# A change to a kernel

A Trainium2 kernel in Tile. Each change is traced through the code before it is run; then its result is given, and at the end why.

## The inputs

From the reference program:

~~~python
D_MODEL = 1024
BATCH = 1
SEQ = 256
DEPTH = 2
CHUNK = 64
Q_BLOCK = 128
NORM_EPS = 1e-6
POOL_WIDTH = D_MODEL // 4
POOL_GROUPS = 4
POOL_GROUP_DIM = POOL_WIDTH // POOL_GROUPS
POOL_WINDOWS = (2, 4, 8, 16)
CONV_WIDTH = D_MODEL // 4
CONV_K = 3
SGU_WIDTH = D_MODEL // 4
SGU_GROUPS = 4
SGU_GROUP_DIM = SGU_WIDTH // SGU_GROUPS
SGU_SEG = 128
DIFF_HEADS = 4
DIFF_QK_DIM = 64
DIFF_V_DIM = 2 * DIFF_QK_DIM
ATTN_WIDTH = DIFF_HEADS * DIFF_V_DIM
REL_BUCKETS = 32
REL_MAX_DIST = 128
N_SOFTMAX_MAPS = 2 * DIFF_HEADS
N_BRANCH = 4
D_FF = 2816
N_EXPERTS = 8
TOP_K = 2
D_FF_EXPERT = 3584
N_DENSE = (DEPTH + 1) // 2
N_MOE = DEPTH // 2
OFF_POOL = 0
OFF_CONV = OFF_POOL + POOL_WIDTH
OFF_SGU = OFF_CONV + 3 * CONV_WIDTH
OFF_ATTN = OFF_SGU + 2 * SGU_WIDTH
OFF_GATE = OFF_ATTN + 3 * ATTN_WIDTH
IN_COLS = OFF_GATE + N_BRANCH * D_MODEL
kernel_name = "hybrid_pool_conv_sgu_diffattn_moe"
~~~

The reference program's inputs, by name, type and shape:

~~~text
x: float32 [1, 256, 1024]
rel_bias: float32 [32, 8]
norm1_g: float32 [2, 1024]
w_in: float32 [2, 1024, 7168]
pool_w: float32 [2, 4, 64, 64]
pool_scale: float32 [2, 256]
conv_w: float32 [2, 3, 256]
sgu_ln_g: float32 [2, 256]
sgu_w: float32 [2, 4, 128, 128]
sgu_b: float32 [2, 4, 128]
q_norm_g: float32 [2, 64]
k_norm_g: float32 [2, 64]
diff_lambda: float32 [2, 4, 64]
subln_g: float32 [2, 128]
w_branch_pool: float32 [2, 256, 1024]
w_branch_conv: float32 [2, 256, 1024]
w_branch_sgu: float32 [2, 256, 1024]
w_branch_attn: float32 [2, 512, 1024]
w_out: float32 [2, 1024, 1024]
norm2_g: float32 [2, 1024]
ffn_w_gate_up: float32 [1, 1024, 5632]
ffn_w_down: float32 [1, 2816, 1024]
router_w: float32 [1, 1024, 8]
moe_w_gate_up: float32 [1, 8, 1024, 7168]
moe_w_down: float32 [1, 8, 3584, 1024]
~~~

## The kernel

This version passes the check below. Parts that the changes do not touch are left out, as marked.

~~~python
import math
from contextlib import ExitStack
import numpy as np
import concourse.bass as bass
import concourse.tile as tile
from concourse import mybir
from concourse._compat import with_exitstack
F32 = mybir.dt.float32
F32R = mybir.dt.float32r
I32 = mybir.dt.int32
U32 = mybir.dt.uint32
AF = mybir.ActivationFunctionType
OP = mybir.AluOpType
AX = mybir.AxisListType
S = 256
D = 1024
KT = 8
HEADS = 4
OFF_POOL, OFF_CONV, OFF_SGU, OFF_ATTN, OFF_GATE = 0, 256, 1024, 1536, 3072
IN_COLS = 7168
D_FF = 2816
FE = 3584
NE = 8
EPS = 1e-6
NEG = -1e30
RAW_BUFS = 8
AHEAD = 4
HL_BUFS = 6
@with_exitstack
def trunk(ctx: ExitStack, tc: tile.TileContext, x, rel_bias, norm1_g, w_in, pool_w, pool_scale,
          conv_w, sgu_ln_g, sgu_w, sgu_b, q_norm_g, k_norm_g, diff_lambda, subln_g,
          w_branch_pool, w_branch_conv, w_branch_sgu, w_branch_attn, w_out, norm2_g,
          ffn_w_gate_up, ffn_w_down, router_w, moe_w_gate_up, moe_w_down,
          c_bucket, c_count, out):
    nc = tc.nc
    mm = nc.tensor.matmul
    V = nc.vector
    A = nc.scalar
    const = ctx.enter_context(tc.tile_pool(name="const", bufs=1))
    rawp = ctx.enter_context(tc.tile_pool(name="raw", bufs=RAW_BUFS))
    hlp = ctx.enter_context(tc.tile_pool(name="hl", bufs=HL_BUFS))
    psm = ctx.enter_context(tc.tile_pool(name="psm", bufs=4, space=bass.MemoryType.PSUM))
    dram = ctx.enter_context(tc.tile_pool(name="scratch", bufs=1, space=bass.MemoryType.DRAM))
    ctx.enter_context(tc.manual_schedule())
    def cols(w, c0):
        return (w[:, c0:c0 + 256].rearrange("(k p) c -> p k c", p=128), (8, 256))
    def rows(w, r0):
        return (w[r0:r0 + 256, :].rearrange("(k p) c -> p k c", p=128), (2, 1024))
    def wide(w, half, c0):
        return (w[half * 512:half * 512 + 512, c0:c0 + 512].rearrange("(k p) c -> p k c", p=128), (4, 512))
    blocks = []
    for l in range(2):
        def gates(b):
            return [cols(w_in[l], OFF_GATE + b * D + 256 * i) for i in range(4)]
        def projection(w):
            return [rows(w[l], 256 * i) for i in range(w.shape[1] // 256)]
        blocks += [cols(w_in[l], OFF_ATTN + 256 * i) for i in range(6)]
        blocks += [cols(w_in[l], OFF_POOL + 256 * i) for i in range(4)]
        blocks += projection(w_branch_pool) + gates(0)
        blocks += [cols(w_in[l], OFF_SGU + 256 * i) for i in range(2)]
        blocks += projection(w_branch_conv) + gates(1)
        blocks += projection(w_branch_sgu) + gates(2)
        blocks += projection(w_branch_attn) + gates(3)
        blocks += projection(w_out)
        if l == 0:
            n = D_FF // 256
            for j in range(n + 1):
                if j < n:
                    blocks += [cols(ffn_w_gate_up[0], 256 * j), cols(ffn_w_gate_up[0], D_FF + 256 * j)]
                if j:
                    blocks += [rows(ffn_w_down[0], 256 * (j - 1))]
    GE = FE // 512
    NG = NE * GE
    def expert_blocks():
        for i in range(NG + 1):
            if i < NG:
                e, j = divmod(i, GE)
                for c0 in (512 * j, FE + 512 * j):
                    blocks.extend([wide(moe_w_gate_up[0, e], 0, c0), wide(moe_w_gate_up[0, e], 1, c0)])
            if i:
                e, j = divmod(i - 1, GE)
                blocks.extend([rows(moe_w_down[0, e], 512 * j), rows(moe_w_down[0, e], 512 * j + 256)])
    expert_blocks()
    pos = {"prep": 0, "use": 0}
    ready = {}
    raw = {}
    fetched = set()
    def fetch(u):
        i, half = divmod(u, 2)
        if u in fetched:
            return
        src, (a, c) = blocks[i]
        hs = slice(half * a // 2, (half + 1) * a // 2)
        if half == 0:
            raw[i] = rawp.tile([128, a, c], F32, tag="raw", name="raw")
        if i < 2 or i >= len(blocks) - 4:
            fetched.add(u)
            nc.sync.dma_start(raw[i][:, hs], src[:, hs])
        else:
            fetched.update((u, u + 1))
            nc.sync.dma_start(raw[i], src)
    def prep(u):
        fetch(u)
        i, half = divmod(u, 2)
        a, c = blocks[i][1]
        t = raw[i][:, half * a // 2:(half + 1) * a // 2]
        h = hlp.tile([128, a // 2, c], F32R, tag="h", name="wh")
        lo = hlp.tile([128, a // 2, c], F32R, tag="l", name="wl")
        A.copy(h, t)
        V.tensor_sub(lo, t, h.bitcast(F32))
        ready[u] = (h, lo)
    def prep_to(u):
        while pos["prep"] <= u:
            prep(pos["prep"])
            pos["prep"] += 1
    def nxt():
        u = pos["use"]
        pos["use"] += 1
        prep_to(min(u + AHEAD, 2 * len(blocks) - 1))
        return ready.pop(u)
    def mm3(o, lh, ll, rh, rl, start, stop):
        mm(o, lh, rh, start=start, stop=False, skip_group_check=True)
        mm(o, lh, rl, start=False, stop=False, skip_group_check=True)
        mm(o, ll, rh, start=False, stop=stop, skip_group_check=True)
    loaded = {"set": None}
    TANH_SETS = ("exp_and_others", "gelu_and_others", "silu_and_others")
    def act_set(*names):
        if loaded["set"] not in names:
            A.preload_act_table_set(names[0])
            loaded["set"] = names[0]
    LN_EXP = "natural_log_exp_and_others"
    psa = {}
    def bank(tag="mm"):
        return (psm if tag == "mm" else psa["p"]).tile([128, 512], F32, tag=tag, name=tag)
    vrow = const.tile([128, 128], F32, name="vrow")
    nc.gpsimd.memset(vrow, 0.0)
    A.dma_start(vrow[0:16], norm1_g.rearrange("l (k p) -> (l k) p", p=128))
    act_set(LN_EXP)
    def vector_rows():
        A.dma_start(vrow[16:32], norm2_g.rearrange("l (k p) -> (l k) p", p=128))
        A.dma_start(vrow[32:36], pool_scale.rearrange("l (k p) -> (l k) p", p=128))
        A.dma_start(vrow[36:48], conv_w.rearrange("l j (k p) -> (l j k) p", p=128))
        A.dma_start(vrow[48:50], subln_g)
        for h in range(2):
            A.dma_start(vrow[50:52, h * 64:h * 64 + 64], q_norm_g)
            A.dma_start(vrow[52:54, h * 64:h * 64 + 64], k_norm_g)
    jp = const.tile([128, 128], F32, name="jp")
    nc.gpsimd.iota(jp, pattern=[[1, 128]], base=0, channel_multiplier=-1,
                   allow_small_or_imprecise_dtypes=True)
    ident = const.tile([128, 128], F32, name="ident")
    V.tensor_scalar(ident, jp, 0.0, None, op0=OP.is_equal)
    ones = const.tile([128, 128], F32, name="ones")
    V.memset(ones, 1.0)
    hT = const.tile([128, KT, S], F32, tag="h", name="hT")
    cv = const.tile([128, 128], F32, name="cv")
    g2c = cv[:, 24:32]
    dense = ExitStack()
    dw = dense.enter_context(tc.tile_pool(name="dense", bufs=1))
    psa["p"] = dense.enter_context(tc.tile_pool(name="psa", bufs=4, space=bass.MemoryType.PSUM))
    xt = dw.tile([128, 2, D], F32, tag="merged", name="xt")
    x2 = x[0].rearrange("(i p) d -> p i d", p=128)
    for i in range(2):
        nc.sync.dma_start(xt[:, :, i * 512:i * 512 + 512], x2[:, :, i * 512:i * 512 + 512])
        fetch(i)
    oneh = dw.tile([32, 384], F32, tag="at", name="oneh")
    nc.gpsimd.dma_start(oneh, c_bucket)
    rbt = dw.tile([32, 8], F32, name="rbt")
    nc.gpsimd.dma_start(rbt, rel_bias)
    flip = dw.tile([128, 128], F32, name="flip")
    jq = dw.tile([128, 128], F32, tag="e", name="jq")
    nc.gpsimd.iota(jq, pattern=[[1, 128]], base=-127, channel_multiplier=1,
                   allow_small_or_imprecise_dtypes=True)
    V.tensor_scalar(flip, jq, 0.0, None, op0=OP.is_equal)
    pair = const.tile([128, 2], F32, name="pair")
    V.memset(pair, 0.0)
    V.memset(pair[0:64, 0:1], 1.0)
    V.memset(pair[64:128, 1:2], 1.0)
    count = const.tile([128, 2, 16], F32, name="count")
    xh = const.tile([128, KT, S], F32R, tag="xh", name="xh")
    xl = const.tile([128, KT, S], F32R, tag="xl", name="xl")
    rb = dw.tile([128, S], F32, name="rb")
    def bc2(t):
        return t[:, None, :].to_broadcast([128, 2, S])
    def v2(ps):
        return ps.rearrange("p (n t) -> p n t", n=2)
    def newton(r, r0, v, t):
        V.scalar_tensor_tensor(t, v, -0.5, r0, op0=OP.mult, op1=OP.mult)
        V.tensor_mul(t, t, r0)
        V.scalar_tensor_tensor(r, t, 1.5, r0, op0=OP.add, op1=OP.mult)
    def rs_begin(name, ss, n, r2=None):
        shape = list(ss.shape)
        v = dw.tile(shape, F32, tag=f"rs_{name}_v", name=f"rs_{name}_v")
        y = dw.tile(shape, F32, tag=f"rs_{name}_y", name=f"rs_{name}_y")
        t = dw.tile(shape, F32, tag=f"rs_{name}_t", name=f"rs_{name}_t")
        r = dw.tile(shape, F32, tag=f"rs_{name}_r", name=f"rs_{name}_r")
        if r2 is None:
            V.tensor_scalar(v, ss, 1.0 / n, EPS, op0=OP.mult, op1=OP.add)
        else:
            V.tensor_mul(v, ss, r2)
            V.tensor_scalar(v, v, 1.0 / n, EPS, op0=OP.mult, op1=OP.add)
        act_set(LN_EXP)
        A.activation(y, v, AF.Ln)
        A.activation(y, y, AF.Exp, scale=-0.5)
        return r, y, v, t
    def rs_end(rs):
        newton(*rs)
        return rs[0]
    def work(i, pad=0):
        return dw.tile([128, 2, S + pad], F32, tag=f"w{i}", name=f"w{i}")
    sqs = {}
    def norm_in(b, g):
        for k in (2 * b, 2 * b + 1):
            A.activation(xh[:, k], hT[:, k], AF.Copy, scale=g[:, k:k + 1])
            V.scalar_tensor_tensor(xl[:, k], hT[:, k], g[:, k:k + 1], xh[:, k].bitcast(F32),
                                   op0=OP.mult, op1=OP.subtract)
    def norm_sq():
        for b in range(4):
            sqs[b] = work(b)
            A.activation(sqs[b], hT[:, 2 * b:2 * b + 2], AF.Square)
            if b % 2:
                V.tensor_add(sqs[b], sqs[b], sqs[b - 1])
        V.tensor_add(sqs[3], sqs[3], sqs[1])
    nr = {}
    def norm_a():
        ps = bank()
        for i in range(2):
            for n in range(2):
                mm(ps[:, i:i + 1], sqs[3][:, n, i * 128:i * 128 + 128], ones[:, 0:1], start=(n == 0), stop=(n == 1))
        nr["rs"] = rs_begin("n", ps[:, 0:2], D)
        nr["tok"] = rs_end(nr["rs"])
    def norm_b():
        ps = bank()
        for i in range(2):
            nc.tensor.transpose(ps[:, i * 128:i * 128 + 128], nr["tok"][:, i:i + 1].to_broadcast([128, 128]), ident)
        V.tensor_copy(rb, ps[:, 0:S])
    def cm_block(ps):
        for half in range(2):
            h, lo = nxt()
            for kk in range(4):
                k = half * 4 + kk
                for n in range(2):
                    c = slice(n * 128, n * 128 + 128)
                    mm3(ps[:, n * S:n * S + S], h[:, kk, c], lo[:, kk, c], xh[:, k], xl[:, k],
                        k == 0 and n == 0, k == KT - 1)
    def tm_block(ps):
        for half in range(2):
            h, lo = nxt()
            for kk in range(4):
                k = half * 4 + kk
                for i in range(2):
                    t = slice(i * 128, i * 128 + 128)
                    mm3(ps[:, i * S:i * S + S], xh[:, k, t], xl[:, k, t], h[:, kk], lo[:, kk],
                        k == 0 and i == 0, k == KT - 1)
    def row_block(accs, yh, yl, k0, first, last, hook=None):
        def part(b, k, w):
            for n in range(2):
                c = slice((2 * b + n) * 128, (2 * b + n + 1) * 128)
                mm3(accs[b][:, n * S:n * S + S], w[0][:, 0, c], w[1][:, 0, c], yh[:, k0 + k], yl[:, k0 + k],
                    first and n == 0 and k == 0, last and k == 1)
        w = [nxt(), nxt()]
        for b in range(4):
            for k in range(2):
                part(b, k, w[k])
            if hook:
                hook(b)
    xin = {}
    def x_flip(b):
        ps = xin[b] = bank("ac")
        for n in range(2):
            for i in range(2):
                nc.tensor.transpose(ps[:, n * S + i * 128:n * S + i * 128 + 128],
                                    xt[:, i, (2 * b + n) * 128:(2 * b + n + 1) * 128], ident)
    def x_split(b):
        for n in range(2):
            k = 2 * b + n
            src = xin[b][:, n * S:n * S + S]
            A.activation(xh[:, k], src, AF.Copy, scale=cv[:, k:k + 1])
            V.scalar_tensor_tensor(xl[:, k], src, cv[:, k:k + 1], xh[:, k].bitcast(F32),
                                   op0=OP.mult, op1=OP.subtract)
    def x_keep(b):
        A.copy(hT[:, 2 * b:2 * b + 2], v2(xin[b]))
    x_flip(0)
    ps = bank()
    nc.tensor.transpose(ps[:, 0:16], vrow[0:16], ident[0:16, 0:16])
    V.tensor_copy(cv[:, 0:16], ps[:, 0:16])
    vector_rows()
    x_flip(1)
    x_split(0)
    x_split(1)
    prep_to(0)
    x_flip(2)
    x_flip(3)
    bias = dw.tile([128, 8, 256], F32, name="bias")
    ps = bank()
    mm(ps[0:8, :384], rbt, oneh, start=True, stop=True)
    vb = dw.tile([8, 384], F32, tag="e", name="vb")
    A.copy(vb, ps[0:8, :384])
    relb = dram.tile([8, 384], F32, name="relb")
    nc.gpsimd.dma_start(relb, vb)
    x_split(2)
    x_split(3)
    prep_to(1)
    for b in range(4):
        x_keep(b)
    nc.gpsimd.dma_start(count, c_count)
    def bias_rows():
        t = dw.tile([128, 8, 256], F32, tag="merged", name="brev")
        nc.gpsimd.dma_start(t, bass.AP(tensor=relb.tensor, offset=relb.offset, ap=[[1, 128], [384, 8], [1, 256]]))
        return t
    def place_bias(p):
        def f():
            ps = bank()
            mm(ps, flip, brev["t"][:, 2 * p:2 * p + 2].rearrange("p m k -> p (m k)"), start=True, stop=True)
            A.copy(bias[:, 2 * p:2 * p + 2], ps.rearrange("p (m k) -> p m k", m=2))
            nc.gpsimd.memset(bias[0:64, 2 * p:2 * p + 2, 192:256], NEG)
        return f
    brev = {}
    def vector_columns():
        ps = bank()
        nc.tensor.transpose(ps[:, 0:128], vrow, ident)
        V.tensor_copy(cv[:, 16:128], ps[:, 16:128])
    def token_mix(l, done):
# ... lines 323 to 327 left out
        def loads():
            dl = dw.tile([128, 4, 64], F32, tag="g1", name="dl")
            nc.gpsimd.dma_start(dl, bass.AP(tensor=diff_lambda.tensor, offset=diff_lambda.offset + l * 256,
                                            ap=[[0, 128], [64, 4], [1, 64]]))
            sw = dw.tile([128, 4, 128], F32, tag="g0", name="sw")
            nc.gpsimd.dma_start(sw, sgu_w[l].rearrange("g p q -> p g q"))
            pw = dw.tile([128, 2, 128], F32, tag="at", name="pw")
            nc.gpsimd.memset(pw, 0.0)
            lg = dw.tile([128, 256], F32, name="lg")
            sb = dw.tile([128, 2, 128], F32, name="sb")
            for s in range(2):
                h = slice(s * 64, s * 64 + 64)
                nc.gpsimd.dma_start(pw[h, :, h], pool_w[l, s:4:2].rearrange("t c d -> c t d"))
                nc.gpsimd.dma_start(sb[h], bass.AP(tensor=sgu_b.tensor, offset=sgu_b.offset + (l * 4 + s) * 128,
                                                   ap=[[0, 64], [256, 2], [1, 128]]))
            nc.gpsimd.dma_start(lg, bass.AP(tensor=sgu_ln_g.tensor, offset=sgu_ln_g.offset + l * 256,
                                            ap=[[0, 128], [1, 256]]))
            small.update(pw=pw, sw=sw, lg=lg, sb=sb, dl=dl)
        def gains():
            qg = dw.tile([128, 1], F32, name="qg")
            V.tensor_scalar(qg, cv[:, 50 + l:51 + l], 0.125, None, op0=OP.mult)
            sg = dw.tile([128, 1], F32, name="sg")
            V.tensor_scalar(sg, cv[:, 48 + l:49 + l], 1.0 - lam_init, None, op0=OP.mult)
            small.update(qg=qg, sg=sg)
        def lam_value():
            dl = small["dl"]
            pr = dw.tile([128, 2, 64], F32, tag="ysh", name="dlp")
            sm = dw.tile([128, 2], F32, name="dls")
            lam = dw.tile([128, 1], F32, name="lam")
            V.tensor_mul(pr, dl[:, 0:4:2], dl[:, 1:4:2])
            V.tensor_reduce(sm, pr, axis=AX.X, op=OP.add)
            act_set(LN_EXP, "exp_and_others")
            A.activation(sm, sm, AF.Exp)
            V.scalar_tensor_tensor(lam, sm[:, 0:1], lam_init, sm[:, 1:2], op0=OP.add, op1=OP.subtract)
            small.update(lam=lam)
        def sgu_weights():
            ps = bank()
            for g in range(4):
                nc.tensor.transpose(ps[:, g * 128:g * 128 + 128], small["sw"][:, g], ident)
            wt = dw.tile([128, 4, 128], F32, name="wt")
            V.tensor_copy(wt, ps.rearrange("p (g q) -> p g q", g=4))
            nc.gpsimd.affine_select(wt, wt, pattern=[[0, 4], [1, 128]], compare_op=OP.is_ge, fill=0.0,
                                    base=0, channel_multiplier=-1)
            small["wt"] = wt
        qk = [dw.tile([128, 4, S], F32, tag=n, name=n) for n in ("q", "k")]
        va = dw.tile([128, 2, 512], F32, name="va")
        qsq = {}
        def qk_evac(b):
            def f(ps):
                A.copy(qk[b // 2][:, 2 * (b % 2):2 * (b % 2) + 2], v2(ps))
                qsq[b] = work(b)
                A.activation(qsq[b], v2(ps), AF.Square)
            return f
        def qk_ss(w):
            def f():
                ps = bank()
                for t in range(4):
                    for i in range(2):
                        mm(ps[:, i * 8 + 2 * t:i * 8 + 2 * t + 2],
                           qsq[2 * w + t // 2][:, t % 2, i * 128:i * 128 + 128], pair, start=True, stop=True)
                r2 = dw.tile([128, 2], F32, name="r2")
                V.tensor_mul(r2, nr["tok"], nr["tok"])
                qsq["rs", w] = rs_begin("q", ps[:, 0:16].rearrange("p (i g) -> p i g", i=2), 64,
                                        r2[:, :, None].to_broadcast([128, 2, 8]))
            return f
        def qk_r(w):
            def f():
                r = rs_end(qsq["rs", w])
                V.tensor_mul(r, r, nr["tok"][:, :, None].to_broadcast([128, 2, 8]))
                x = qsq["r", w] = dw.tile([128, 2, 8, 64], F32, tag="ot", name="rx")
                for i in range(2):
                    A.copy(x[:, i], r[:, i, :, None].to_broadcast([128, 8, 64]))
            return f
        def qk_norm(w):
            def f():
                g = small["qg"] if w == 0 else cv[:, 52 + l:53 + l]
                r = qsq["r", w]
                for b in (2 * w, 2 * w + 1):
                    ps = bank()
                    for n in range(2):
                        t = 2 * (b - 2 * w) + n
                        for i in range(2):
                            nc.tensor.transpose(ps[:, n * S + i * 128:n * S + i * 128 + 128],
                                                r[:, i, 2 * t:2 * t + 2].rearrange("p g c -> p (g c)"), ident)
                    t = qk[w][:, 2 * (b % 2):2 * (b % 2) + 2]
                    V.scalar_tensor_tensor(t, t, g, v2(ps), op0=OP.mult, op1=OP.mult)
            return f
        def va_evac(b):
            def f(ps):
                for i in range(2):
                    A.activation(va[:, i, b * 256:b * 256 + 256], ps[:, i * S:i * S + S], AF.Copy,
                                 scale=nr["tok"][:, i:i + 1])
            return f
        att = {}
        halves = ((0, 256), (256, 384))
        def att_s(h, m):
            def f():
                if m == 0:
                    att[h] = (dw.tile([128, 2, 384], F32, tag="e", name="e"),
                              dw.tile([128, 2, 2], F32, tag="mx", name="mx", bufs=2),
                              dw.tile([128, 2, 2], F32, tag="sm", name="sm", bufs=2))
# ... lines 429 to 441 left out
        def att_d(h):
            def f():
                e, mx, sm = att[h]
                V.reciprocal(sm, sm)
                V.tensor_scalar(sm[:, 1], sm[:, 1], small["lam"], None, op0=OP.mult)
                for i, (a, z) in enumerate(halves):
                    V.tensor_scalar(e[:, 1, a:z], e[:, 1, a:z], sm[:, 1, i:i + 1], None, op0=OP.mult)
                for i, (a, z) in enumerate(halves):
                    V.scalar_tensor_tensor(e[:, 0, a:z], e[:, 0, a:z], sm[:, 0, i:i + 1], e[:, 1, a:z],
                                           op0=OP.mult, op1=OP.subtract)
                att[h] = e
            return f
        def att_t(h):
            def f():
                e = att[h]
                ps = bank()
                for j, c in enumerate((256, 0, 128)):
                    nc.tensor.transpose(ps[:, j * 128:j * 128 + 128], e[:, 0, c:c + 128], ident)
                at = dw.tile([128, 384], F32, tag="at", name="at")
                A.copy(at, ps[:, :384])
                att[h] = at
            return f
        def att_o(h):
            def f():
                if h == 0:
                    att["o"] = dw.tile([128, 4, S], F32, tag="ot", name="ot")
# ... lines 468 to 478 left out
        def att_ss(p):
            def f():
                ps = bank()
                for a in range(2):
                    for i in range(2):
                        mm(ps[:, 2 * a + i:2 * a + i + 1], att["sq"][:, a, i * 128:i * 128 + 128], ones[:, 0:1],
                           start=True, stop=True)
                att["rs"] = rs_begin("o", ps[:, 0:4], 128)
            return f
        def att_r():
            att["r"] = rs_end(att["rs"])
        def att_n(p):
            def f():
                ps = bank()
                for a in range(2):
                    for i in range(2):
                        nc.tensor.transpose(ps[:, a * S + i * 128:a * S + i * 128 + 128],
                                            att["r"][:, 2 * a + i:2 * a + i + 1].to_broadcast([128, 128]), ident)
                o = att["o"][:, 2 * p:2 * p + 2]
                V.scalar_tensor_tensor(o, o, small["sg"], v2(ps), op0=OP.mult, op1=OP.mult)
            return f
        def att_split(p):
            def f():
                if p == 0:
                    att["y"] = [dw.tile([128, 4, S], F32R, tag=n, name="yd" + n) for n in ("q", "k")]
                yd, ydl = att["y"]
                o, h = att["o"][:, 2 * p:2 * p + 2], yd[:, 2 * p:2 * p + 2]
                A.copy(h, o)
                V.tensor_sub(ydl[:, 2 * p:2 * p + 2], o, h.bitcast(F32))
            return f
        w = {}
        ys = {}
        def split(key, src):
            ys[key] = (dw.tile([128, 2, S], F32R, tag="ysh", name="ysh"),
                       dw.tile([128, 2, S], F32R, tag="ysl", name="ysl"))
            A.copy(ys[key][0], src)
            V.tensor_sub(ys[key][1], src, ys[key][0].bitcast(F32))
        def pool_evac(ps):
            for i, n in enumerate(("pa", "p2", "p4")):
                w[n] = work(i, 16)
                nc.gpsimd.memset(w[n][:, :, 0:16], 0.0)
            V.tensor_mul(w["pa"][:, :, 16:], v2(ps), bc2(rb))
        def pool_sums():
            e = 16 + S
            lo, hi = slice(0, 64), slice(64, 128)
            pa, p2, p4 = w["pa"], w["p2"], w["p4"]
            pd = w["pd"] = work(3)
            def take(part, t, src, win):
                V.tensor_mul(pd[part, t, 0:16], src[part, t, 16:32], count[part, t])
                V.scalar_tensor_tensor(pd[part, t, 16:], src[part, t, 32:], 1.0 / win, pa[part, t, 32:],
                                       op0=OP.mult, op1=OP.subtract)
# ... lines 530 to 536 left out
            take(hi, 1, p4, 16)
            V.tensor_sub(pd[:, :, 0:16], pd[:, :, 0:16], pa[:, :, 16:32])
        def pool_mix():
            ps = bank()
            for t in range(2):
                mm(ps[:, t * S:t * S + S], small["pw"][:, t], w["pd"][:, t], start=True, stop=True)
            for t in range(2):
                A.activation(w["pd"][:, t], ps[:, t * S:t * S + S], AF.Copy, scale=psc[:, t:t + 1])
        def conv_b(ps):
            w["cb"] = work(0)
            V.tensor_mul(w["cb"], v2(ps), bc2(rb))
        def conv_c(ps):
            w["cc"] = work(1)
            V.tensor_mul(w["cc"], v2(ps), bc2(rb))
        def conv_h(ps):
            cz = w["cz"] = work(2, 16)
            nc.gpsimd.memset(cz[:, :, 0:2], 0.0)
            V.tensor_mul(cz[:, :, 2:2 + S], v2(ps), bc2(rb))
            V.tensor_mul(cz[:, :, 2:2 + S], cz[:, :, 2:2 + S], w["cc"])
        def conv_mix():
            cc, cz = w["cc"], w["cz"]
            for t in range(2):
                V.tensor_scalar(cc[:, t], cz[:, t, 0:S], cw[:, t:t + 1], None, op0=OP.mult)
                V.scalar_tensor_tensor(cc[:, t], cz[:, t, 1:S + 1], cw[:, 2 + t:3 + t], cc[:, t],
                                       op0=OP.mult, op1=OP.add)
                V.scalar_tensor_tensor(cc[:, t], cz[:, t, 2:S + 2], cw[:, 4 + t:5 + t], cc[:, t],
                                       op0=OP.mult, op1=OP.add)
            V.tensor_mul(cc, cc, w["cb"])
        vs = dw.tile([128, 4, 2], F32, name="vs")
        def u_evac(ps):
            u = w["u"] = work(0)
            V.tensor_mul(u, v2(ps), bc2(rb))
            act_set("gelu_and_others")
            A.activation(u, u, AF.Gelu)
        def v_evac(ps):
            vn = w["vn"] = work(1)
            act_set("gelu_and_others")
            for i in range(2):
                A.activation(vn[:, i], ps[:, i * S:i * S + S], AF.Gelu, scale=nr["tok"][:, i:i + 1],
                             accum_out=vs[:, 0, i:i + 1])
        def v_norm():
            vn = w["vn"]
            V.tensor_scalar(vs[:, 0], vs[:, 0], 1.0 / 256, None, op0=OP.mult)
            s = work(2)
            for i in range(2):
                V.tensor_scalar(vn[:, i], vn[:, i], vs[:, 0, i:i + 1], None, op0=OP.subtract)
                A.activation(s[:, i], vn[:, i], AF.Square, accum_out=vs[:, 1, i:i + 1])
        def v_rs():
            w["rs"] = rs_begin("v", vs[:, 1], 256)
        def v_scale():
            vn, r = w["vn"], rs_end(w["rs"])
            for i in range(2):
                V.scalar_tensor_tensor(vn[:, i], vn[:, i], r[:, i:i + 1], small["lg"],
                                       op0=OP.mult, op1=OP.mult)
        def sgu_mix():
            vn, u = w["vn"], w["u"]
            ps = bank()
            for t in range(2):
                for s in range(2):
                    g = 2 * t + s
                    for n in range(2):
                        mm(ps[s * 64:s * 64 + 64, t * S + n * 128:t * S + n * 128 + 128],
                           vn[:, n, g * 64:g * 64 + 64], small["wt"][:, g], start=True, stop=True)
            sv = work(2)
            for t in range(2):
                V.tensor_add(sv[:, t].rearrange("p (n q) -> p n q", n=2),
# ... lines 603 to 605 left out
        acc = {}
        def project(yh, yl, n):
            acc["p"] = [bank("ac") for _ in range(4)]
            for j in range(n):
                row_block(acc["p"], yh, yl, 2 * j, j == 0, j == n - 1)
        def gate_evac(b, j):
            def f(ps):
                if b == 0 and j == 0:
                    acc["m"] = dw.tile([128, KT, S], F32, tag="merged", name="merged")
                g = acc["g"] = dw.tile([128, 2, S], F32, tag=f"g{j % 2}", name="gate")
                V.tensor_mul(g, v2(ps), bc2(rb))
                act_set(*TANH_SETS)
                A.activation(g, g, AF.Tanh, scale=0.5)
            return f
        def gate_merge(b, j):
            g = acc["g"]
            m = acc["m"][:, 2 * j:2 * j + 2]
            if b == 0:
                V.scalar_tensor_tensor(m, g, 1.0, v2(acc["p"][j]), op0=OP.add, op1=OP.mult)
            else:
                V.scalar_tensor_tensor(g, g, 1.0, v2(acc["p"][j]), op0=OP.add, op1=OP.mult)
                V.tensor_add(m, m, g)
        def merged_split(j):
            m = acc["m"][:, 2 * j:2 * j + 2]
            A.copy(xh[:, 2 * j:2 * j + 2], m)
            V.tensor_sub(xl[:, 2 * j:2 * j + 2], m, xh[:, 2 * j:2 * j + 2].bitcast(F32))
        side = {}
        def at(i, *fs):
            side.setdefault(i, []).extend(fs)
        at(2, qk_ss(0))
        at(3, qk_r(0))
        at(3, *((vector_columns, gains) if l == 0 else (gains,)))
        at(4, qk_norm(0), qk_ss(1))
        at(5, qk_r(1))
        at(7, lam_value)
        at(8, sgu_weights)
        at(6, qk_norm(1), pool_sums)
        at(8, pool_mix)
        at(9, lambda: split("a", w["pd"]))
        at(10, conv_mix)
        at(11, lambda: split("b", w["cc"]))
        at(16, v_norm)
        at(17, v_rs)
        at(18, v_scale)
        at(19, sgu_mix)
        at(20, lambda: split("c", w["u"]))
        if l == 0:
            for p in range(4):
# ... lines 654 to 657 left out
            at(i + 2, att_d(h))
            at(i + 3, att_t(h))
            at(i + 4, att_o(h))
        for p, i in enumerate((17, 23)):
            at(i, att_ss(p))
            at(i + 1, att_r)
            at(i + 2, att_n(p))
            at(i + 3, att_split(p))
        for i in side:
            side[i].sort(key=lambda f: 0 if "att_t" in f.__qualname__ else 1)
        n = 0
        def after():
            nonlocal n
            for f in side.pop(n, []):
                f()
            n += 1
        def block(f, kind=cm_block, first=(), last=()):
            ps = bank()
            kind(ps)
            for s in first:
                s()
            f(ps)
            after()
            for s in last:
                s()
        def gates(b):
            for j in range(4):
                block(gate_evac(b, j), first=[lambda: merged_split(0)] if b == 3 and j == 3 else (),
                      last=[lambda: gate_merge(b, j)])
        if l == 0:
            loads()
            brev["t"] = bias_rows()
            norm_sq()
        block(qk_evac(0), last=(norm_a, loads) if l else (norm_a,))
        block(qk_evac(1), last=(norm_b,))
        for b in range(2, 4):
            block(qk_evac(b))
        for b in range(2):
            block(va_evac(b), tm_block)
        for f in (pool_evac, conv_b, conv_c, conv_h):
            block(f)
        project(*ys["a"], 1)
        after()
        gates(0)
        block(u_evac)
        block(v_evac, tm_block)
        project(*ys["b"], 1)
        after()
        gates(1)
        project(*ys["c"], 1)
        after()
        gates(2)
        assert not side, side
        project(*att["y"], 2)
        gates(3)
        for j in range(1, 4):
            merged_split(j)
        accs = [bank() for _ in range(4)]
        for j in range(4):
            row_block(accs, xh, xl, 2 * j, j == 0, j == 3, residual(accs, 0.5, done) if j == 3 else None)
    def residual(accs, scale, done):
        def f(b):
            V.scalar_tensor_tensor(hT[:, 2 * b:2 * b + 2], v2(accs[b]), scale, hT[:, 2 * b:2 * b + 2],
                                   op0=OP.mult, op1=OP.add)
            done(b)
        return f
    def then_norm(g):
        def done(b):
            if b:
                norm_in(b - 1, g)
            if b == 3:
                norm_in(3, g)
                norm_sq()
        return done
    def ffn(done):
        n = D_FF // 256
        accs = [bank("ac") for _ in range(4)]
        act = {}
        for j in range(n + 1):
            if j < n:
                pg = bank()
                cm_block(pg)
                if j == 0:
                    norm_a()
                tg = work(j % 2)
                tu = work(2 + j % 2)
                act_set("silu_and_others")
                if j:
                    V.tensor_mul(tg, v2(pg), bc2(rb))
                    A.activation(tg, tg, AF.Silu)
                pu = bank()
                cm_block(pu)
                if j == 0:
                    norm_b()
                    V.tensor_mul(tg, v2(pg), bc2(rb))
                    A.activation(tg, tg, AF.Silu)
                V.tensor_mul(tu, v2(pu), bc2(rb))
                V.tensor_mul(tu, tu, tg)
                ah = dw.tile([128, 2, S], F32R, tag=f"g{j % 2}", name="ah")
                al = dw.tile([128, 2, S], F32R, tag=("ysh", "ysl")[j % 2], name="al")
                A.copy(ah, tu)
                V.tensor_sub(al, tu, ah.bitcast(F32))
                act[j] = (ah, al)
            if j:
                row_block(accs, *act.pop(j - 1), 0, j == 1, j == n, residual(accs, 1.0, done) if j == n else None)
    token_mix(0, then_norm(cv[:, 16:24]))
    ffn(then_norm(cv[:, 8:16]))
    moe = ctx.enter_context(ExitStack())
    rwg = const.tile([128, KT, NE], F32, name="rwg")
    nc.gpsimd.dma_start(rwg, router_w[0].rearrange("(k p) e -> p k e", p=128))
    V.tensor_mul(rwg, rwg, g2c[:, :, None].to_broadcast([128, KT, NE]))
    iota8 = const.tile([128, NE], F32, name="iota8")
    nc.gpsimd.iota(iota8, pattern=[[1, NE]], base=0, channel_multiplier=0, allow_small_or_imprecise_dtypes=True)
    tri = const.tile([128, 128], F32, name="tri")
    V.tensor_scalar(tri, jp, 0.0, None, op0=OP.is_gt)
    slots = const.tile([128, 128], F32, name="slots")
    nc.gpsimd.iota(slots, pattern=[[1, 128]], base=0, channel_multiplier=0, allow_small_or_imprecise_dtypes=True)
    ssq = const.tile([128, 2, 2], F32, name="ssq")
    th = const.tile([128, 2, D], F32R, tag="xh", name="th")
    tl = const.tile([128, 2, D], F32R, tag="xl", name="tl")
    tok = {}
    def logits(b):
        if b == 0:
            tok["l"] = bank("ac")
        for k in (2 * b, 2 * b + 1):
            for i in range(2):
                mm(tok["l"][:, i * 8:i * 8 + 8], hT[:, k, i * 128:i * 128 + 128], rwg[:, k],
                   start=(i == 0 and k == 0), stop=(k == KT - 1), skip_group_check=True)
    def to_tokens(half):
        for i in range(2):
            ps = tok[half, i] = bank("ac" if i + 2 * half < 3 else "mm")
            for j in range(4):
                nc.tensor.transpose(ps[:, j * 128:j * 128 + 128],
                                    hT[:, half * 4 + j, i * 128:i * 128 + 128], ident)
    def tok_hi(half, i):
        c = slice(half * 512, half * 512 + 512)
        A.copy(th[:, i, c], tok[half, i])
    def tok_lo(half, i):
        c = slice(half * 512, half * 512 + 512)
        V.tensor_sub(tl[:, i, c], tok[half, i], th[:, i, c].bitcast(F32))
    def tok_sq(half, i):
        s = dw.tile([128, 2, S], F32, tag=f"w{i}", name="tsq")
        A.activation(s.rearrange("p n t -> p (n t)"), tok[half, i], AF.Square, accum_out=ssq[:, half, i:i + 1])
    def routed(b):
        if b:
            logits(b - 1)
        if b == 2:
            to_tokens(0)
        if b == 3:
            for i in range(2):
                tok_hi(0, i)
                tok_lo(0, i)
# ... lines 810 to 812 left out
    lg = const.tile([128, 2, NE], F32, name="lg")
    V.tensor_copy(lg, tok["l"][:, 0:16].rearrange("p (i e) -> p i e", i=2))
    top = const.tile([128, 2, 8], F32, name="top")
    idx = const.tile([128, 2, 8], U32, name="idx")
    idf = const.tile([128, 2, 2], F32, name="idf")
    msk = const.tile([128, 2, 2, NE], F32, name="msk")
    M = const.tile([128, 2, NE], F32, name="M")
# ... lines 820 to 823 left out
    for i in range(2):
        V.tensor_tensor(msk[:, i], iota8[:, None, :].to_broadcast([128, 2, NE]),
                        idf[:, i, :, None].to_broadcast([128, 2, NE]), op=OP.is_equal)
    V.tensor_add(M, msk[:, :, 0], msk[:, :, 1])
    pp = bank()
# ... lines 829 to 834 left out
    posm = const.tile([128, 2, NE], F32, name="posm")
    V.tensor_scalar(posm, M, -4096.0, 4096.0, op0=OP.mult, op1=OP.add)
    V.tensor_add(posm, posm, pp[:, 0:16].rearrange("p (i e) -> p i e", i=2))
    for half in range(2):
        for i in range(2):
            tok_sq(half, i)
    dense.close()
    md = moe.enter_context(tc.tile_pool(name="moe", bufs=1, reuse_waits="tile"))
    psy = moe.enter_context(tc.tile_pool(name="psy", bufs=2, space=bass.MemoryType.PSUM))
    sel = {}
    def one_hot(p, src):
        s = md.tile([128, 2, 256], F32R, tag="sel", name="sel")
        for i in range(2):
            for a in range(2):
                V.tensor_scalar(s[:, i, a * 128:a * 128 + 128], slots, src[:, i, 2 * p + a:2 * p + a + 1], None,
                                op0=OP.is_equal)
        return s
    XH, XL = {}, {}
    def gather(p):
        s = sel[p]
        XH[p] = md.tile([128, KT, 256], F32R, tag="gxh", name="gxh", bufs=2)
        XL[p] = md.tile([128, KT, 256], F32R, tag="gxl", name="gxl", bufs=2)
        for kk in range(4):
            gather_part(p, kk)
    def gather_part(p, kk):
        s = sel[p]
        ps = bank()
        for n in range(2):
# ... lines 863 to 865 left out
            for i in range(2):
                mm(o, th[:, i, c], s[:, i], start=(n == 0 and i == 0), stop=False, skip_group_check=True)
                mm(o, tl[:, i, c], s[:, i], start=False, stop=(i == 1), skip_group_check=True)
        for n in range(2):
# ... lines 870 to 877 left out
    st = md.tile([128, 8, 2], F32, name="st")
    tab = md.tile([128, 2, NE, 2], F32, name="tab")
# ... lines 880 to 898 left out
    ST = {}
    def pair_meta(p):
        s = sel[p]
        sf = s.bitcast(F32)
        ps = psy.tile([128, 512], F32, tag="tr", name="tr")
        rw = md.tile([128, 2, 2], F32, tag="rw", name="rw", bufs=2)
# ... lines 905 to 909 left out
        ps = psy.tile([128, 512], F32, tag="tr", name="tr")
# ... lines 911 to 914 left out
        t = md.tile([128, 2, 256], F32R, tag="selt", name="selt", bufs=2)
# ... lines 916 to 919 left out
    most = md.tile([128, 1], F32, name="most")
    mosti = md.tile([128, 1], I32, name="mosti")
    def count_tokens():
        pc = psy.tile([128, 512], F32, tag="tr", name="tr")
        mm(pc[:, 0:8], ones, M[:, 0], start=True, stop=False)
        mm(pc[:, 0:8], ones, M[:, 1], start=False, stop=True)
        V.tensor_reduce(most, pc[:, 0:8], axis=AX.X, op=OP.max)
        V.tensor_copy(mosti, most)
    h2 = const.tile([128, 2, D], F32, tag="h", name="h2")
    acts = {}
    yacc = {}
    def up(e, meta=None):
# ... lines 932 to 934 left out
        def gate():
            tg = md.tile([128, 512], F32, tag="tg", name="tg")
            act_set("silu_and_others")
            A.activation(tg, res[0], AF.Silu, scale=slot_rw[e][:, 0:1])
            return tg
# ... lines 940 to 954 left out
        ta = md.tile([128, 512], F32, tag="ta", name="ta")
        V.scalar_tensor_tensor(ta, res[1], slot_rw[e][:, 0:1], tg, op0=OP.mult, op1=OP.mult)
        return ta
    def flip_act(ta):
        ps = psy.tile([128, 512], F32, tag="tr", name="tr")
        for j in range(4):
            nc.tensor.transpose(ps[:, j * 128:j * 128 + 128], ta[:, j * 128:j * 128 + 128], ident)
        ah = md.tile([128, 4, 128], F32R, tag="ah", name="ah", bufs=2)
        al = md.tile([128, 4, 128], F32R, tag="al", name="al", bufs=2)
        A.copy(ah, ps.rearrange("p (j t) -> p j t", j=4))
        V.tensor_sub(al, ps.rearrange("p (j t) -> p j t", j=4), ah.bitcast(F32))
        return ah, al
    def down(e, j, ah, al, mid):
        if j == 0:
            yacc[e] = [psy.tile([128, 512], F32, tag=f"y{n}", name="y", bufs=1) for n in range(2)]
        for f in range(4):
            h, lo = nxt()
            if f == 2:
                mid()
            for n in range(2):
                c = slice(n * 512, n * 512 + 512)
                mm3(yacc[e][n], ah[:, f], al[:, f], h[:, 0, c], lo[:, 0, c], j == 0 and f == 0,
                    j == GE - 1 and f == 3)
    YS = {}
    def y_out(e):
        w = slot_rw[e][:, 1:2]
        yh = md.tile([128, D], F32R, tag="yh", name="yh")
        yl = md.tile([128, D], F32R, tag="yl", name="yl")
        for n in range(2):
            c = slice(n * 512, n * 512 + 512)
            A.activation(yh[:, c], yacc[e][n], AF.Copy, scale=w)
            V.scalar_tensor_tensor(yl[:, c], yacc[e][n], w, yh[:, c].bitcast(F32),
                                   op0=OP.mult, op1=OP.subtract)
        YS[e] = (yh, yl)
    def scatter(e, part):
        yh, yl = YS[e]
        n, i = divmod(part, 2)
        c = slice(n * 512, n * 512 + 512)
        ps = psy.tile([128, 512], F32, tag="tr", name="tr")
        mm(ps, ST[e][:, i * 128:i * 128 + 128], yh[:, c], start=True, stop=False)
        mm(ps, ST[e][:, i * 128:i * 128 + 128], yl[:, c], start=False, stop=True)
        V.tensor_add(h2[:, i, c], h2[:, i, c], ps)
    o2 = out[0].rearrange("(i p) d -> p i d", p=128)
    def experts(src):
        first = src is posm
        for i in range(NG + 1):
            e, j = divmod(i, GE)
            if i < NG:
# ... lines 1003 to 1005 left out
                if e % 2 == 1 and e + 1 < NE:
                    p = e // 2 + 1
                    if j == 2:
                        sel[p] = one_hot(p, src)
                        XH[p] = md.tile([128, KT, 256], F32R, tag="gxh", name="gxh", bufs=2)
                        XL[p] = md.tile([128, KT, 256], F32R, tag="gxl", name="gxl", bufs=2)
# ... lines 1012 to 1019 left out
            def flip():
                if i < NG:
                    acts[i] = flip_act(ta)
# ... lines 1023 to 1037 left out
    with tc.If(over > 128):
        expert_blocks()
        pos2 = md.tile([128, 2, NE], F32, name="pos2")
# ... lines 1041 to 1045 left out
_INS = ['x', 'rel_bias', 'norm1_g', 'w_in', 'pool_w', 'pool_scale', 'conv_w', 'sgu_ln_g', 'sgu_w', 'sgu_b',
# ... lines 1047 to 1049 left out
_OUTS = [((1, 256, 1024), 'float32')]
# ... lines 1051 to 1064 left out
def kernel(**inputs):
# ... lines 1066 to 1071 left out
    for name, a in given.items():
        a = np.ascontiguousarray(a)
        arrays[f"in_{name}_dram"] = a
        args.append(nc.dram_tensor(f"in_{name}_dram", a.shape, mybir.dt.from_np(a.dtype), kind="ExternalInput").ap())
    for i, (shape, dtype) in enumerate(_OUTS):
        args.append(nc.dram_tensor(f"out_{i}_dram", shape, mybir.dt.from_np(np.dtype(dtype)),
# ... lines 1078 to 1083 left out
~~~

## The check

Each version is built for the chip and then run in the instruction-level simulator with its race detector on. The run must end, and the outputs must be finite and agree with the reference within bounds. A version can fail by a data race, a semaphore race, a deadlock, NaN or inf, wrong values, a read of memory that it has not written, or a refusal by the build. The simulator fills memory that was never written with NaN and refuses most reads of bytes that still belong to an earlier tile. Tile gives a tile its slot at its first write; tiles of one tag take their slots in the order in which the code first writes them, while other ready work may be reordered; a deadlock over slots is found when the kernel is built.

## Change 1, to the kernel above

~~~diff
--- before.py
+++ after.py
@@ -54,13 +54,15 @@
             return [cols(w_in[l], OFF_GATE + b * D + 256 * i) for i in range(4)]
         def projection(w):
             return [rows(w[l], 256 * i) for i in range(w.shape[1] // 256)]
-        blocks += [cols(w_in[l], OFF_ATTN + 256 * i) for i in range(6)]
-        blocks += [cols(w_in[l], OFF_POOL + 256 * i) for i in range(4)]
-        blocks += projection(w_branch_pool) + gates(0)
+        def branch(b, w):
+            g = gates(b)
+            return g[:1] + projection(w) + g[1:]
+        blocks += [cols(w_in[l], OFF_ATTN + 256 * i) for i in range(5)]
+        blocks += [cols(w_in[l], OFF_POOL), cols(w_in[l], OFF_ATTN + 256 * 5)]
+        blocks += [cols(w_in[l], OFF_CONV + 256 * i) for i in range(3)]
+        blocks += branch(0, w_branch_pool)
         blocks += [cols(w_in[l], OFF_SGU + 256 * i) for i in range(2)]
-        blocks += projection(w_branch_conv) + gates(1)
-        blocks += projection(w_branch_sgu) + gates(2)
-        blocks += projection(w_branch_attn) + gates(3)
+        blocks += branch(1, w_branch_conv) + branch(2, w_branch_sgu) + branch(3, w_branch_attn)
         blocks += projection(w_out)
         if l == 0:
             n = D_FF // 256
@@ -137,13 +139,13 @@
     A.dma_start(vrow[0:16], norm1_g.rearrange("l (k p) -> (l k) p", p=128))
     act_set(LN_EXP)
     def vector_rows():
-        A.dma_start(vrow[16:32], norm2_g.rearrange("l (k p) -> (l k) p", p=128))
-        A.dma_start(vrow[32:36], pool_scale.rearrange("l (k p) -> (l k) p", p=128))
-        A.dma_start(vrow[36:48], conv_w.rearrange("l j (k p) -> (l j k) p", p=128))
-        A.dma_start(vrow[48:50], subln_g)
+        nc.sync.dma_start(vrow[16:32], norm2_g.rearrange("l (k p) -> (l k) p", p=128))
+        nc.sync.dma_start(vrow[32:36], pool_scale.rearrange("l (k p) -> (l k) p", p=128))
+        nc.sync.dma_start(vrow[36:48], conv_w.rearrange("l j (k p) -> (l j k) p", p=128))
+        nc.sync.dma_start(vrow[48:50], subln_g)
         for h in range(2):
-            A.dma_start(vrow[50:52, h * 64:h * 64 + 64], q_norm_g)
-            A.dma_start(vrow[52:54, h * 64:h * 64 + 64], k_norm_g)
+            nc.sync.dma_start(vrow[50:52, h * 64:h * 64 + 64], q_norm_g)
+            nc.sync.dma_start(vrow[52:54, h * 64:h * 64 + 64], k_norm_g)
     jp = const.tile([128, 128], F32, name="jp")
     nc.gpsimd.iota(jp, pattern=[[1, 128]], base=0, channel_multiplier=-1,
                    allow_small_or_imprecise_dtypes=True)
@@ -162,6 +164,9 @@
     for i in range(2):
         nc.sync.dma_start(xt[:, :, i * 512:i * 512 + 512], x2[:, :, i * 512:i * 512 + 512])
         fetch(i)
+    for u in (2, 3):
+        fetch(u)
+    vector_rows()
     oneh = dw.tile([32, 384], F32, tag="at", name="oneh")
     nc.gpsimd.dma_start(oneh, c_bucket)
     rbt = dw.tile([32, 8], F32, name="rbt")
@@ -233,9 +238,11 @@
         for i in range(2):
             nc.tensor.transpose(ps[:, i * 128:i * 128 + 128], nr["tok"][:, i:i + 1].to_broadcast([128, 128]), ident)
         V.tensor_copy(rb, ps[:, 0:S])
-    def cm_block(ps):
+    def cm_block(ps, mid=None):
         for half in range(2):
             h, lo = nxt()
+            if half and mid:
+                mid()
             for kk in range(4):
                 k = half * 4 + kk
                 for n in range(2):
@@ -277,13 +284,13 @@
             A.activation(xh[:, k], src, AF.Copy, scale=cv[:, k:k + 1])
             V.scalar_tensor_tensor(xl[:, k], src, cv[:, k:k + 1], xh[:, k].bitcast(F32),
                                    op0=OP.mult, op1=OP.subtract)
-    def x_keep(b):
-        A.copy(hT[:, 2 * b:2 * b + 2], v2(xin[b]))
+    def x_keep():
+        for b in range(4):
+            A.copy(hT[:, 2 * b:2 * b + 2], v2(xin[b]))
     x_flip(0)
     ps = bank()
     nc.tensor.transpose(ps[:, 0:16], vrow[0:16], ident[0:16, 0:16])
     V.tensor_copy(cv[:, 0:16], ps[:, 0:16])
-    vector_rows()
     x_flip(1)
     x_split(0)
     x_split(1)
@@ -300,8 +307,6 @@
     x_split(2)
     x_split(3)
     prep_to(1)
-    for b in range(4):
-        x_keep(b)
     nc.gpsimd.dma_start(count, c_count)
     def bias_rows():
         t = dw.tile([128, 8, 256], F32, tag="merged", name="brev")
@@ -638,10 +643,11 @@
         at(4, qk_norm(0), qk_ss(1))
         at(5, qk_r(1))
         at(7, lam_value)
-        at(8, sgu_weights)
-        at(6, qk_norm(1), pool_sums)
-        at(8, pool_mix)
-        at(9, lambda: split("a", w["pd"]))
+        at(9 if l == 0 else 5, sgu_weights)
+        at(5, pool_sums)
+        at(6, qk_norm(1))
+        at(7, pool_mix)
+        at(8, lambda: split("a", w["pd"]))
         at(10, conv_mix)
         at(11, lambda: split("b", w["cc"]))
         at(16, v_norm)
@@ -661,8 +667,8 @@
         for p, i in enumerate((17, 23)):
             at(i, att_ss(p))
             at(i + 1, att_r)
-            at(i + 2, att_n(p))
-            at(i + 3, att_split(p))
+            at(i + 3 - p, att_n(p))
+            at(i + 4 - p, att_split(p))
         for i in side:
             side[i].sort(key=lambda f: 0 if "att_t" in f.__qualname__ else 1)
         n = 0
@@ -680,36 +686,32 @@
             after()
             for s in last:
                 s()
-        def gates(b):
+        def gates(b, y):
             for j in range(4):
-                block(gate_evac(b, j), first=[lambda: merged_split(0)] if b == 3 and j == 3 else (),
-                      last=[lambda: gate_merge(b, j)])
+                block(gate_evac(b, j), first=[lambda: merged_split(0)] if b == 3 and j == 3 else ())
+                if j == 0:
+                    project(*y(), 2 if b == 3 else 1)
+                    after()
+                gate_merge(b, j)
         if l == 0:
             loads()
             brev["t"] = bias_rows()
-            norm_sq()
-        block(qk_evac(0), last=(norm_a, loads) if l else (norm_a,))
-        block(qk_evac(1), last=(norm_b,))
-        for b in range(2, 4):
-            block(qk_evac(b))
-        for b in range(2):
-            block(va_evac(b), tm_block)
-        for f in (pool_evac, conv_b, conv_c, conv_h):
+        block(qk_evac(0), first=() if l else (x_keep, norm_sq), last=(loads,) if l else ())
+        block(qk_evac(1), last=(norm_a,))
+        block(qk_evac(2), last=(norm_b,))
+        block(qk_evac(3))
+        block(va_evac(0), tm_block)
+        block(pool_evac)
+        block(va_evac(1), tm_block)
+        for f in (conv_b, conv_c, conv_h):
             block(f)
-        project(*ys["a"], 1)
-        after()
-        gates(0)
+        gates(0, lambda: ys["a"])
         block(u_evac)
         block(v_evac, tm_block)
-        project(*ys["b"], 1)
-        after()
-        gates(1)
-        project(*ys["c"], 1)
-        after()
-        gates(2)
+        gates(1, lambda: ys["b"])
+        gates(2, lambda: ys["c"])
+        gates(3, lambda: att["y"])
         assert not side, side
-        project(*att["y"], 2)
-        gates(3)
         for j in range(1, 4):
             merged_split(j)
         accs = [bank() for _ in range(4)]
@@ -732,32 +734,37 @@
     def ffn(done):
         n = D_FF // 256
         accs = [bank("ac") for _ in range(4)]
-        act = {}
+        act, tg = {}, {}
+        def silu(j, pg):
+            t = tg[j] = work(j % 2)
+            V.tensor_mul(t, v2(pg), bc2(rb))
+            act_set("silu_and_others")
+            A.activation(t, t, AF.Silu)
+        def combine(j, pu):
+            tu = work(2 + j % 2)
+            V.tensor_mul(tu, v2(pu), bc2(rb))
+            V.tensor_mul(tu, tu, tg.pop(j))
+            ah = dw.tile([128, 2, S], F32R, tag=f"g{j % 2}", name="ah")
+            al = dw.tile([128, 2, S], F32R, tag=("ysh", "ysl")[j % 2], name="al")
+            A.copy(ah, tu)
+            V.tensor_sub(al, tu, ah.bitcast(F32))
+            act[j] = (ah, al)
+        def scaled(pg, pu):
+            norm_b()
+            silu(0, pg)
+            combine(0, pu)
         for j in range(n + 1):
             if j < n:
                 pg = bank()
-                cm_block(pg)
-                if j == 0:
-                    norm_a()
-                tg = work(j % 2)
-                tu = work(2 + j % 2)
-                act_set("silu_and_others")
+                cm_block(pg, (lambda: scaled(*first)) if j == 1 else None)
                 if j:
-                    V.tensor_mul(tg, v2(pg), bc2(rb))
-                    A.activation(tg, tg, AF.Silu)
+                    silu(j, pg)
                 pu = bank()
-                cm_block(pu)
-                if j == 0:
-                    norm_b()
-                    V.tensor_mul(tg, v2(pg), bc2(rb))
-                    A.activation(tg, tg, AF.Silu)
-                V.tensor_mul(tu, v2(pu), bc2(rb))
-                V.tensor_mul(tu, tu, tg)
-                ah = dw.tile([128, 2, S], F32R, tag=f"g{j % 2}", name="ah")
-                al = dw.tile([128, 2, S], F32R, tag=("ysh", "ysl")[j % 2], name="al")
-                A.copy(ah, tu)
-                V.tensor_sub(al, tu, ah.bitcast(F32))
-                act[j] = (ah, al)
+                cm_block(pu, norm_a if j == 0 else None)
+                if j:
+                    combine(j, pu)
+                else:
+                    first = pg, pu
             if j:
                 row_block(accs, *act.pop(j - 1), 0, j == 1, j == n, residual(accs, 1.0, done) if j == n else None)
     token_mix(0, then_norm(cv[:, 16:24]))
~~~

### Trace

1. The hunks in order.
 - Weight list: attention 5 blocks, pool, attention block 5, conv 3, then `branch` = gate 0, projection, gates 1..3.
 - `vector_rows`: ACT queue to sync queue, called earlier, with `fetch(2)`, `fetch(3)` before it; touches `vrow` rows 16..53 and the second raw tile.
 - `cm_block` gains `mid`, called after the second `nxt()`.
 - `x_keep` loops over all four `xin` banks (tag "ac") and moves into the first block; `norm_sq` follows it.
 - Side table: `sgu_weights`, `pool_sums`, `pool_mix`, split "a", `att_n`, `att_split` get new indices.
 - `gates` runs `project` after gate 0; `norm_a` and `norm_b` run one block later.
 - `ffn`: block 0's evacuation is deferred into the middle of block 1's gate matmuls. Tags w0..w3, g0/g1, ysh/ysl and "mm" banks.

2. Does consumption match the weight list? The calls take qk 0..3 (attention 0..3), `va_evac(0)` (attention 4), `pool_evac` (OFF_POOL = 0), `va_evac(1)` (attention 5), then `conv_b`, `conv_c`, `conv_h` from OFF_CONV = 256, 512, 768. `gates(0)` takes one gate, one 256-row projection of two halves through `w = [nxt(), nxt()]`, then three gates. SGU's two blocks follow, then branches 1, 2, 3. The attention branch has 512 rows, thus two `rows` entries, and `project(*y(), 2 if b == 3 else 1)` runs two row blocks. The list and the calls agree, shapes included.

3. `vrow`: `nc.gpsimd.memset(vrow, 0.0)` is traced before all the DMAs, and Tile orders the sync DMAs behind it. The rows 16..53 are disjoint from `vrow[0:16]` on the ACT queue. The full read is `vector_columns` at index 3, also traced later. `fetch(2)` creates `raw[1]` and moves its first half; `fetch(3)` its second half, because `i < 2`. `prep` later finds both units in `fetched`. Two raw tiles of eight are in use.

4. Block numbering, counting each `after()`: qk are 0..3, va0 4, pool 5, va1 6, conv 7, 8, 9. Gates(0): 10, projection 11, then 12, 13, 14. u 15, v 16. Gates(1): 17, projection 18, 19..21. Gates(2): 22, 23, 24..26. Gates(3): 27, 28, 29..31. `assert not side` now comes after 31, and the visible indices reach 27 at most.

5. Are hT and the squares in time? In block 0 for l = 0, `first=(x_keep, norm_sq)` runs after the matmuls and before `qk_evac`. `x_keep` writes hT for all four b, then `norm_sq` writes w0..w3 and folds into `sqs[3]` (w3). `qk_evac(0)` takes w0 and `qk_evac(1)` w1, both dead after the additions. `norm_a` after block 1 reads w3, and block 3 is the next to write w3 again. `qk_ss(0)` at index 2 needs `nr["tok"]`, made at the end of block 1. `rb` is made after block 2 and first read in block 5. For l = 1 `norm_sq` ran in the ffn's last `done`; the same lifetimes hold. The "ac" banks stay held until `x_keep`; the next visible "ac" request is the projection after block 10.

6. Pool and conv tags. `pool_evac` (block 5) takes w0..w2; `qsq[2]` and `qsq[3]` were last read by `qk_ss(1)` at 4. `pool_sums` at 5 takes w3 after `pool_evac` in program order. `pool_mix` at 7, split "a" at 8. `conv_b` takes w0 in block 7, after `pa`'s last read at 5. Split "a" takes ysh after `lam_value`'s `dlp` at 7. Split "b" runs at 11, in the `after()` that follows `project(*y(), ...)`, so projection a has been traced before ysh is rewritten. Split "c" at 20 comes after projection b, which precedes 18. Some lines of `pool_sums` are omitted; its own order inside is unchanged.

7. Tags g0, g1, "merged". `sw` is in g0: `sgu_weights` reads it at 9 (l = 0) or 5 (l = 1), before `gate_evac(0, 0)` writes g0 in block 10. `dl` in g1 is read at 7, before block 12. "merged" still holds `brev` for `place_bias`, whose indices are omitted. The tile call for `merged` is in block 10, but its first write is `gate_merge(0, 0)`, after `after()` number 11. Formerly the first write also came after index 11. The limit on `place_bias` has not moved.

8. `gate_merge` and "ac": `acc["g"]` of j = 0 survives the projection, since no other gate is traced between. `project` replaces `acc["p"]` only after `gate_merge(b - 1, 3)` has read the previous banks. `merged_split(0)` in block 31 comes after `gate_merge(3, 0)` at the end of the j = 0 trip.

9. Attention tail: `att_ss(0)` 17, `att_r` 18, `att_n(0)` 20, `att_split(0)` 21; for p = 1: 23, 24, 25, 26. `att["r"]` is read at 20, before the second `att_r` at 24. `att["y"]` is complete at 26, before the projection after 27. Tags q and k are retaken one index later than formerly, which only loosens them. `att_s` and `att_o` are partly omitted; `va` is complete at 6.

10. ffn banks: can the "mm" tag jam? Block 0 writes pg0, then pu0's first half, then `norm_a`'s bank in `mid`; block 1 writes pg1's first half, then `norm_b` asks for a fifth tile. pg0, pu0 and pg1 are live, and pg0 is read only after `rb`, which needs `norm_b`. With strict rotation the fifth tile would want pg0's slot and lock. But `norm_a`'s bank has its last read in `rs_begin`'s `V.tensor_scalar(v, ss, ...)`, traced earlier, so that slot is released by work that waits on nothing later. Tile allocates from a pool of free slots, hence that one is available and the four suffice. After `scaled` pg0 and pu0 are released, and pu1 finds space.

11. ffn queues and data. `scaled(*first)` reads `first`, bound at j = 0. `act[0]` is set in `combine(0)` before `act.pop(0)` in trip 1. `silu(0)` takes w0, `combine(0)` w2, `silu(1)` w1, `combine(1)` w3; `norm_a` read w3 before. `row_block` for j - 1 reads g0/ysh or g1/ysl, the two alternating as formerly. In the last trip j = 11 only the row block runs. Weight prefetch: `nxt` at u prepares u + 4, whose slot of six was unit u - 2's, whose matmuls are already issued; the transposes of `norm_b` sit after them, so DVE does not wait on PE work behind itself.

12. Engine legality: `x_keep` is an ACT read of PSUM into fp32 SBUF, which the Trainium skill's PSUM page allows. `act_set` calls precede each activation in trace order. Bank groups: `norm_a` in `mid` writes its own bank, so its start flag clears no open group's bits, those being cleared per bank by that page. No new tag or larger shape appears, so space is unchanged.

13. Weighing: no fault follows from the printed lines. The riskiest access is `norm_b`'s bank in ffn trip 1, closed by the early release of `norm_a`'s bank through `V.tensor_scalar(v, ss, ...)`. The remaining risk is a lock there if slots rotated strictly, or a clash with omitted attention lines. The forecast is a pass.

Verdict before the run: it passes the check (chance of passing: 82 in 100).

### Result

The version passed the check.

## Why change 1 passed

A near version deadlocked:

~~~text
DeadlockException: Deadlock detected!
Tile w0_270 (needed by I-271, InstActivation from kernel.py::224) is waiting for a slot of tag 'w0' (without tag= or offset=, a tile's tag is its name) of pool 'dense' (bufs=1); all of that tag's slots are held by w0_264.
Tile raw_944 (needed by I-945, InstDMACopy from kernel.py::103) is waiting for a slot of tag 'raw' (without tag= or offset=, a tile's tag is its name) of pool 'raw' (bufs=8); all of that tag's slots are held by raw_282, raw_359, raw_444, raw_520, raw_612, raw_699, raw_776, raw_866.
If the tiles on a line above must be live at the same time, raise bufs= for their tag or give some of them another tag.
[cut]
~~~

From that version to this one:

~~~diff
--- before.py
+++ after.py
@@ -697,5 +697,5 @@
             loads()
             brev["t"] = bias_rows()
-        block(qk_evac(0), last=(x_keep, norm_sq) if l == 0 else (loads,))
+        block(qk_evac(0), first=() if l else (x_keep, norm_sq), last=(loads,) if l else ())
         block(qk_evac(1), last=(norm_a,))
         block(qk_evac(2), last=(norm_b,))
~~~

The change postpones the copies into `hT` and the squares of `norm_sq` until the first attention block. `norm_sq` takes `work(0)` to `work(3)`, tags w0 to w3, one slot each, and `qk_evac(0)` also takes `work(0)`. What keeps them apart is `block(qk_evac(0), first=() if l else (x_keep, norm_sq), last=(loads,) if l else ())`: the squares are traced before `qk_evac`, so `sqs[0]` is folded away by `V.tensor_add` and its slot is free when `qsq[0]` needs it.

The near version had `last=(x_keep, norm_sq) if l == 0`. There `qsq[0]` takes w0 first and is read only by `qk_ss(0)` at index 2. `sqs[0]` then asks for the same slot. The message fits: w0_270, needed by an `InstActivation`, waits on w0_264; likely these are `sqs[0]` and `qsq[0]`, though the message does not name them. The later ACT copies follow the waiting square, `norm_a`'s matmuls read `sqs[3]`, which depends on it, and `qk_ss(0)` comes behind `norm_a` on TensorE, so the slot is never released. The line on raw_944, with all eight slots held, is likely a consequence: those tiles wait for `A.copy` calls behind the same square.

The rule comes from the code (one slot for each of the tags w0 to w3 in `dense`, trace order under `manual_schedule`) and the message.

On a chip. No chip run of this version is shown, and a pass in the simulator leaves that open.

The trace in hindsight. The forecast was right. Step 5 decided it: it sets `norm_sq` before `qk_evac` and finds that `qk_evac(0)` takes w0 "dead after the additions", which is the order the near version broke.

Step 4, "the visible indices reach 27 at most": the highest printed index is 26, from `at(i + 4 - p, att_split(p))` with i = 23 and p = 1, as step 9 itself gives. The conclusion on the assert stands for the printed entries.

Steps 6, 7 and 9 rest partly on omitted lines of `pool_sums`, `place_bias`'s indices, `att_s` and `att_o`. The pass settles those doubts for the simulator, and step 10's doubt about a fifth "mm" tile: four slots were enough. Step 13 ranked that bank as riskiest, whereas the near run broke at w0.

To carry over. When a change moves a helper that writes single-slot scratch tags next to a block that uses the same tag, list which tile takes the slot first and where its last reader is traced. If that reader must wait for work that needs the second tile, or that stands behind its first write on an ordered queue, the slot can never be freed.
